# A change to a kernel

A Trainium2 kernel in Tile. Each change is traced through the code before it is run; then its result is given, and at the end why.

## The inputs

From the reference program:

~~~python
D_MODEL = 1024
BATCH = 1
SEQ = 256
DEPTH = 1
MIX_WIDTH = D_MODEL
HEAD_DIM = 64
SWA_Q_HEADS = 8
SWA_KV_HEADS = 2
SWA_GROUP = SWA_Q_HEADS // SWA_KV_HEADS
WINDOW = 128
BLOCK = 128
DIFF_HEADS = 4
DIFF_VDIM = 2 * HEAD_DIM
Q_BLOCK = 128
SWA_Q_COLS = SWA_Q_HEADS * HEAD_DIM
SWA_KV_COLS = SWA_KV_HEADS * HEAD_DIM
DIFF_QK_COLS = DIFF_HEADS * 2 * HEAD_DIM
DIFF_V_COLS = DIFF_HEADS * DIFF_VDIM
IN_COLS = SWA_Q_COLS + 2 * SWA_KV_COLS + 2 * DIFF_QK_COLS + DIFF_V_COLS
SWA_OUT = SWA_Q_HEADS * HEAD_DIM
DIFF_OUT = DIFF_HEADS * DIFF_VDIM
MEM_LEN = 256
CROSS_HEADS = 4
CROSS_HEAD_DIM = D_MODEL // CROSS_HEADS
D_FF = 4 * D_MODEL
ROPE_THETA = 10000.0
NORM_EPS = 1e-5
DEPTH_2 = 2
D_FF_2 = 2816
N_EVEN = (DEPTH_2 + 1) // 2
N_ODD = DEPTH_2 // 2
N_ADA = 9
EPS = 1e-6
NEG_INF = -1e30
CONV_WIDTH = 512
CONV_GROUPS = 8
CONV_TAPS = 3
MLA_HEADS = 8
MLA_NOPE = 64
MLA_ROPE = 32
MLA_V = 64
Q_LORA = 256
KV_LORA = 128
HY_IN = 3 * CONV_WIDTH + Q_LORA + KV_LORA + MLA_ROPE
def setup_inputs(seed=0):
    out = dict(first_inputs(seed))
    for name, value in second_inputs(seed + 1).items():
        if name != "x":
            out[name + "_2"] = value
    return out
def setup_inputs(seed=0):
    import zlib
    import numpy as np
    out = dict(_drawn_inputs(seed))
    spreads = {}
    factors = {'g_mix': 3.006,
     'sinks': 7.919,
     'lambda_q1': 3.711,
     'lambda_k2': 8.0,
     'g_diff': 4.324,
     'g_cross': 8.0,
     'g_mem': 8.0,
     'g_mlp': 3.185,
     'g_final': 2.747,
     'norm_g_2': 5.022,
     'final_g_2': 8.43,
     'hy_q_norm_2': 60.353,
     'hy_kv_norm_2': 64.0,
     'nsa_cmp_pe_2': 57.976,
     'nsa_gate_b_2': 64.0,
     'nsa_cmp_w1_2': 3.115}
    for name, (base, spread) in spreads.items():
        noise = np.random.default_rng([zlib.crc32(name.encode()), seed]).standard_normal(out[name].shape)
        drawn = base * np.exp(spread * noise) if base else spread * noise
        out[name] = __import__('jax').numpy.asarray(drawn.astype(out[name].dtype))
    for name, factor in factors.items():
        out[name] = (out[name] * factor).astype(out[name].dtype)
    return out
~~~

## The kernel

This version passes the check below. Parts that the changes do not touch are left out, as marked.

~~~python
import math
from collections import deque
from contextlib import ExitStack
import numpy as np
import concourse.bass as bass
import concourse.tile as tile
from concourse import mybir
import concourse._compat as _compat
def _warn_once_fixed(msg, *args, **kwargs):
    pass
_compat.warn_once_per_call_stack = _warn_once_fixed
_compat.log.warn_once_per_call_stack = _warn_once_fixed
F = mybir.dt.float32
R = mybir.dt.float32r
# ... lines 15 to 17 left out
OP = mybir.AluOpType
AX = mybir.AxisListType
P = 128
S = 256
D = 1024
KD = D // P
# ... lines 24 to 29 left out
LEAD = 1
HY = 14
NS = 20
# ... lines 33 to 39 stand in the diff
WARM = 13
ADA_FROM = 24
ADA_TO = 90
def _tiles(w):
    K, M = w.shape
    return w.reshape(K // P, P, M // P, P).transpose(0, 2, 1, 3)
def _units(seq):
    T, _, n = seq.shape
    per = 2048 // n
    assert T % per == 0
    u = seq.reshape(T // per, per, P, n).transpose(0, 2, 1, 3)
    return np.ascontiguousarray(u).reshape(T // per, P, per * n)
def pack_pairs(w):
    t = _tiles(w)
    K, M = t.shape[:2]
# ... lines 55 to 77 left out
def layout(i):
# ... lines 79 to 96 left out
    cv = g("w_ckv")[0][:, D:]
# ... lines 98 to 150 left out
def constants():
# ... lines 152 to 164 left out
    kz = np.zeros((P, 32))
# ... lines 166 to 180 left out
    join = lambda xs: np.ascontiguousarray(np.concatenate([x.astype(np.float32) for x in xs], 1))
# ... lines 182 to 184 left out
        self.at, o = {}, 0
# ... lines 186 to 197 left out
        self.fn, self.unit, self.sub, self.raw, self.late, self.more = fn, unit, sub, raw, late, more
# ... lines 199 to 223 left out
class Kernel:
    def __init__(self, tc, ctx, dram, out):
        self.tc, self.nc, self.dram, self.out = tc, tc.nc, dram, out
        pool = lambda n, b, **k: ctx.enter_context(tc.tile_pool(name=n, bufs=b, **k))
        self.const = pool("const", 1)
        self.work = pool("work", 2)
        self.gp = pool("gp", GP)
        self.rawp = pool("rawp", RAW_BUFS)
# ... lines 232 to 240 stand in the diff
        return self.work.tile(shape or [P, S], dt, name=name, tag="t", bufs=9)
    def c(self, name, shape, dt=F):
        return self.const.tile(shape, dt, name=name, tag=name)
    def ps(self, name, shape, tag, bufs=2, dt=F):
        return self.psum.tile(shape, dt, name=name, tag=tag, bufs=bufs)
    def otile(self):
        return self.ps("o", [P, S], "O")
    def act(self, out, in_, func=AF.Copy, **k):
        if func in (AF.Exp, AF.Silu, AF.Sqrt, AF.Sin):
            self.now = func
        return self.nc.scalar.activation(out, in_, func, **k)
# ... lines 252 to 261 left out
    def scaled(self, n, out, in_, scale):
        if n:
# ... lines 264 to 281 stand in the diff
            if s.unit is not None and s.unit not in self.index:
                self.index[s.unit] = len(entries)
                entries.append([(nreg + LEAD, 0) if s.raw else (nreg, 1), s.unit, s.raw, []])
                nreg += not s.raw
            if s.sub is not None:
                e = self.index[s.unit]
                self.subs.append((e, len(entries[e][3])))
                entries[e][3].append(s.sub)
        self.order = sorted(range(len(entries)), key=lambda e: entries[e][0])
        self.entries = entries
        self.live, self.raws, self.next_dma = 0, {}, 0
# ... lines 293 to 300 left out
            t = self.rawp.tile([P, 2048], F, name="raw", tag="raw")
# ... lines 302 to 309 left out
    def pump(self, must, ahead=SPLIT_AHEAD):
        while self.next_split <= must + ahead and self.next_split < len(self.subs):
# ... lines 312 to 317 left out
            hi = self.hp.tile([P, 1024], R, name="whi", tag="whi")
            lo = self.hp.tile([P, 1024], R, name="wlo", tag="wlo")
# ... lines 320 to 338 left out
    def run(self, steps):
        self.stream_init(steps)
        s_i = -1
        for s in steps:
# ... lines 343 to 350 left out
            elif s.sub is not None:
# ... lines 352 to 357 left out
                s.fn(*self.parts.pop(s_i))
                if s.lazy:
                    self.pump(s_i, SPLIT_AHEAD + 1 - s.lazy)
            else:
# ... lines 362 to 368 stand in the diff
        def done(pr, ps, behind=True):
            if st is not None and "rbs" not in st:
                st.setdefault("wait", []).append(lambda: done(pr, ps))
            elif pr == head - 1 and behind:
                st["behind"] = lambda: done(pr, ps, False)
            elif pr < head:
                t = [self.g("un") for _ in range(2)]
                b = [self.w("unb", [P, 1], bufs=4) for _ in range(2)]
                for m in range(2):
                    self.nc.vector.tensor_reduce(b[m], ps[m][:, S:S + 2], AX.X, OP.add)
                    self.nc.vector.tensor_tensor(t[m], ps[m][:, :S], st["rbs"], OP.mult)
                    if not biased:
                        self.act(t[m], t[m], AF.Identity, bias=b[m])
                if biased:
                    biased(pr, t, b)
                else:
                    evac(pr, Two(*t))
            else:
                evac(pr, ps)
        for s0 in range(0, total, sub_tiles):
            def fn(hi, lo, s0=s0):
                for t in range(s0, min(s0 + sub_tiles, total)):
                    pr, r = divmod(t, 2 * kc)
# ... lines 392 to 411 stand in the diff
            steps.append(Step(fn, (name, unit0 + u), (o, o + min(sub_tiles, total - s0) * P)))
        return steps
    def singles(self, name, x, kc, evac, early=False):
        steps, state = [], {}
        order = early_order(kc, KD) if early else [(m, k) for m in range(KD) for k in range(kc)]
        for s0 in range(0, KD * kc, 8):
            def fn(hi, lo, s0=s0):
                for t in range(s0, s0 + 8):
                    m, k = order[t]
                    if k == 0:
                        if early and m < KD // 2:
                            if m % 2 == 0:
# ... lines 424 to 434 stand in the diff
            steps.append(Step(fn, (name, u), (o, o + 1024)))
        for n, s in enumerate(steps[-2:]):
            s.lazy, s.quiet = n + 1, True
        return steps
    def rowsteps(self, name, x, width, evac, unit0=0, nk=8, kk=4, sub_k=2, tags=("mm", "mm")):
        steps, state = [], {}
        for k0 in range(0, nk, sub_k):
            def fn(hi, lo, k0=k0):
                if k0 == 0:
                    state["ps"] = [self.ps("mm", [P, 512], t) for t in tags]
                last = k0 + sub_k == nk
                ks = range(k0, k0 + sub_k)
# ... lines 447 to 454 stand in the diff
            steps.append(Step(fn, (name, unit0 + u), (r * width, (r + sub_k) * width)))
        return steps
    def norm_part(self, st, c, n, xc, gain, dst=None):
# ... lines 458 to 464 stand in the diff
            if i == n - 1 or "first" in st:
                self.flush()
        if c in st.get("keep", ()):
            st["xg", c] = self.g("xg")
            nc.gpsimd.tensor_scalar(st["xg", c], xc, gain(c), None, op0=OP.mult)
        gains = st.get("two")
        for key in ("", "2") if gains else ("",):
            sq = self.t("sq")
            if key:
                self.act(sq, xc, AF.Square, scale=gains(c))
            elif st.get("first") and c % 2:
                nc.vector.tensor_mul(sq, xc, xc)
            else:
                self.act(sq, xc, AF.Square)
            if i == n - 1:
                st["last" + key] = sq
            elif i == 0:
# ... lines 482 to 490 left out
    def norm_sum(self, st, width, eps, tag="O", table=None):
        nc = self.nc
        two = "two" in st
        ps = self.ps("ssum", [P, 4], tag)
# ... lines 495 to 521 left out
    def along(self, out, by):
        for tb in range(2):
            self.mm(out[:, tb * P:tb * P + P], by[:, tb:tb + 1].to_broadcast([P, P]), self.eye)
    def norm_bc(self, st, scale=1.0):
        rb = self.ps("rb", [P, S], "S")
        self.along(rb, st["by"])
        st["rbs"] = self.g("rbs") if st.get("own") else self.w("rbs", [P, S], bufs=1)
        self.act(st["rbs"], rb, scale=scale)
        for f in st.pop("wait", ()):
            f()
    def norm_apply(self, st, gain, shift, c0, c1):
        nc = self.nc
        last = None
        for c in range(c0, c1):
            t = self.t("nt")
            if ("xg", c) in st:
# ... lines 538 to 544 stand in the diff
                nc.vector.scalar_tensor_tensor(*last, op0=OP.add, op1=OP.subtract)
# ... lines 546 to 552 stand in the diff
        quiet = lambda xs: [setattr(x, "quiet", True) for x in xs]
        n1 = Step(lambda: self.norm_sum(st, width, eps, table=table))
        n2 = Step(lambda: self.norm_bc(st))
# ... lines 556 to 564 left out
        at = 2 if head == 2 else 3
        st["shift"] = shift
        if "two" not in st and head == 2:
            st["keep"] = range(KD)
        def times_gain():
            for c in range(KD):
                st["xg", c] = self.g("xg")
                self.nc.gpsimd.tensor_scalar(st["xg", c], self.x[:, c, :], gain(c), None, op0=OP.mult)
        out = gs[:1] + [n1] + ([Step(times_gain)] if head == 3 else []) + gs[1:at] + [n2] + gs[at:e - 1]
        out += [ap[0]] + gs[e - 1:e] + [ap[1], Step(behind)] + list(after) + gs[e:]
        quiet(gs[:e + 2])
        return out
# ... lines 577 to 589 stand in the diff
        steps = []
        M = self.M[l]
        def piece(s, q, n):
            kk, b = divmod(n, 2)
            k = 2 * q + kk
            def fn(raw):
                if k == 0 and b == 0:
                    st["acc", s] = self.w("adacc", [P, D], bufs=2)
                half = st["acc", s][:, b * 512:(b + 1) * 512]
                src = raw[:, n * 512:(n + 1) * 512]
                scale = self.sc[:, k:k + 1]
                if k == 0:
                    self.act(half, src, scale=scale)
                elif k in ADA_DVE:
                    nc.vector.scalar_tensor_tensor(half, src, scale, half, op0=OP.mult, op1=OP.add)
                else:
                    self.act(src, src, scale=scale)
                    nc.gpsimd.tensor_tensor(half, half, src, OP.add)
# ... lines 608 to 614 stand in the diff
                        self.mm(ps[32 * g:32 * g + 32, :], self.Z, st["acc", s][:, jh * 512:(jh + 1) * 512])
                n = P if r < 4 else 64
# ... lines 617 to 620 left out
        def post(r):
            def fn():
# ... lines 623 to 629 stand in the diff
                    if s > 8:
                        continue
                    for jh in range(2):
                        g = (2 * s + jh) % 4
                        nc.vector.tensor_add(M[:, s, 4 * jh:4 * jh + 4], tp[:, :, 32 * g],
                                             self.ada_b[:, l, s, 4 * jh:4 * jh + 4])
                    if s in (1, 4, 7):
                        nc.vector.scalar_tensor_tensor(M[:, s, :], M[:, s, :], 1.0, self.norm_g[:, l, s // 3, :],
                                                       op0=OP.add, op1=OP.mult)
                    elif s in (2, 8):
                        nc.vector.tensor_scalar(M[:, s, :], M[:, s, :], 0.5, None, op0=OP.mult)
            return fn
        for s in range(9):
            for q in range(4):
                steps.append([piece(s, q, n) for n in range(4)])
# ... lines 645 to 648 left out
    def with_ada(self, steps):
        units = self.ada_steps(0) + self.ada_steps(1)
        loud = [n for n, s in enumerate(steps) if s.sub is not None and not s.quiet]
        lo, hi = ADA_FROM, len(loud) - ADA_TO
# ... lines 653 to 664 left out
    def scores(self, q, kz, tag="S", mask="caus"):
        ps = self.ps("sc", [P, 3, P], tag)
        if mask == "caus":
            self.mm(ps[:, 0:3:2, :], self.identb, self.mask[:, 0:3:2, :], start=True, stop=False)
        else:
            self.mm(ps, self.identb, self.mask, start=True, stop=False)
        self.mm(ps[:, 0, :], q[:, :P], kz[:, :P], start=False, stop=True)
        self.mm(ps[:, 1:3, :], q[:, P:], kz, start=False, stop=True)
        return ps
    def softmax(self, ps, sink=None, factor=None, roomy=False):
        nc = self.nc
        nm = self.w("nm", [P, 2], bufs=4)
        ps0, ps1 = ps[:, 0, :], ps[:, 1:3, :].rearrange("p a b -> p (a b)")
        nc.vector.tensor_reduce(nm[:, 0:1], ps0, AX.X, OP.max, negate=True)
        nc.vector.tensor_reduce(nm[:, 1:2], ps1, AX.X, OP.max, negate=True)
# ... lines 680 to 686 stand in the diff
        sm = self.w("sm", [P, 2], bufs=4)
        self.act(p[0], ps0, AF.Exp, bias=nm[:, 0:1], accum_out=sm[:, 0:1])
        self.act(p[1], ps1, AF.Exp, bias=nm[:, 1:2], accum_out=sm[:, 1:2])
        se = None
        if sink is not None:
            se = self.w("se", [P, 2], bufs=4)
            self.act(se, nm, AF.Exp, bias=self.sinks[:, sink:sink + 1])
        return p, sm, se, factor
    def inv_sum(self, sm, se, factor):
        nc = self.nc
        if se is not None:
            nc.vector.tensor_add(sm, sm, se)
        r = self.w("r", [P, 2], bufs=4)
        nc.vector.reciprocal(r, sm)
        if factor is not None:
# ... lines 702 to 710 left out
        ps = self.ps("pT", [P, 3, P], "T")
# ... lines 712 to 719 left out
    def rope(self, ps, C, Sn, perm, scale=None, tag="S"):
        raw = self.g("ra")
        self.act(raw, ps)
        def fin(outs):
            nc = self.nc
            rot = self.ps("rot", [P, S], tag)
            self.mm(rot, perm, raw)
            t1 = self.t("rt1")
            t2 = self.t("rt2")
            for t, a, b in ((t1, raw, C), (t2, rot, Sn)):
                if scale is None:
# ... lines 731 to 733 left out
            for rows, dst in outs:
                nc.vector.tensor_add(dst, t1[rows], t2[rows])
        return fin
    def tables_times(self, n, rbs, scale=None):
        out = [self.g("tab") for _ in range(2)]
        for t, a in zip(out, self.tab[n]):
            if scale is None:
                self.nc.vector.tensor_tensor(t, a, rbs, OP.mult)
            else:
# ... lines 743 to 755 stand in the diff
        self.nc.gpsimd.memset(t[z], 0.0)
        return t
    def load_consts(self):
# ... lines 759 to 761 left out
        self.x = self.c("x", [P, KD, S])
# ... lines 763 to 767 left out
        for c in range(2, KD, 2):
# ... lines 769 to 793 left out
    def late_loads(self):
        nc = self.nc
        rowp = self.c("rowp", [P, ROWP.size])
        self.posi = [self.g("posi", I32) for _ in range(2)]
        nc.sync.dma_start(self.posi[0], self.dram["pos"][:, 0, :])
# ... lines 799 to 802 left out
        for n, e in ((0, 384), (384, 640), (640, 896)):
            t = self.w("mtmp", [P, 384], tag="p", bufs=4)
# ... lines 805 to 811 stand in the diff
    def late_consts(self):
        nc = self.nc
# ... lines 814 to 876 left out
    def first_block(self):
        nc = self.nc
        steps = [Step(self.load_consts)]
        st = {}
        xs = lambda c: self.x[:, c, :]
        gcol = lambda n: (lambda c: self.col(n)[:, c:c + 1])
        st["first"] = True
        st0 = st
        def first_part():
            for c in range(KD):
                self.norm_part(st0, c, KD, xs(c), gcol("g_mix"), self.h_dst0)
# ... lines 888 to 890 left out
        self.h_dst0 = self.h_dst()
        steps.append(Step(first_part))
# ... lines 893 to 905 stand in the diff
            if pr == 0:
                pend["tab"] = self.tables_times(0, st0["rbs"])
                pend[0, 0] = self.rope(ps[:, 0, :], *pend["tab"], self.perm64)
                vt = self.t("vat")
                nc.vector.tensor_tensor(vt, ps[:, 1, :], st0["rbs"], OP.mult)
                pend["v"] = vt
            else:
                for m in range(2):
                    pend[pr, m] = self.rope(ps[:, m, :], *pend["tab"], self.perm64, 0.125 if pr < 5 else None)
        def fin_in(pr):
# ... lines 916 to 922 stand in the diff
                    for tb in range(2):
                        nc.tensor.transpose(tp[:, tb, :], vt[:, tb * P:tb * P + P], self.eye)
                    va[0] = self.g("va")
                    self.copy(va[0], tp.rearrange("p a b -> p (a b)"))
                    return
                for m in range(2):
                    if pr < 3:
                        t = qr[2 * (pr - 1) + m] = self.g("qr")
                        outs = [(al, t)]
                    elif pr < 5:
                        t = qd[2 * (pr - 3) + m] = self.g("qd")
                        outs = [(al, t)]
                    else:
                        hd = 2 * (pr - 5) + m
                        for n in range(2):
                            kd[hd, n] = self.zeroed("kd", n)
# ... lines 939 to 951 left out
        for pr in range(2, 7):
# ... lines 953 to 996 left out
        def dN(hd):
            def fn():
# ... lines 999 to 1002 left out
                p1 = self.scale_p(*df.pop((hd, 1)))
# ... lines 1004 to 1011 left out
        def dP(hd):
            def fn():
# ... lines 1014 to 1022 left out
                od = dall["o"][hd]
# ... lines 1024 to 1032 left out
        def dM():
            s = dall["s"]
            nc.vector.reciprocal(s, dall["r"])
            for hd in range(4):
                od = dall["o"][hd]
# ... lines 1038 to 1040 left out
        def dO(hd):
            def fn():
                tp = self.ps("odT", [P, 2, P], "T")
                od = dall["o"][hd]
# ... lines 1045 to 1054 left out
        ck, cv = {}, {}
        def evac_ck(pr, ps):
            for m in range(2):
                ck[2 * pr + m] = self.g("ck")
                nc.vector.tensor_tensor(ck[2 * pr + m], ps[:, m, :], stm["rbs"], OP.mult)
        def evac_cv(half):
            def fn(tb, ps):
                for n in range(2):
                    t = cv[tb, 2 * half + n] = self.g("cv")
                    self.scaled(n, t, ps[:, n * S:(n + 1) * S], stm["rr"][:, tb:tb + 1])
            return fn
        def residual(st, gate, gain, plain=False):
# ... lines 1067 to 1076 stand in the diff
        steps += merge(rest + self.pairs("w_ck", hms, KD, evac_ck, npairs=4), att)
        csteps = []
# ... lines 1079 to 1085 stand in the diff
        def evac_cq(pr, ps):
            for m in range(2):
                t = cq[2 * pr + m] = self.g("cq")
                nc.vector.scalar_tensor_tensor(t, ps[:, m, :], 1.0 / 16, stc["rbs"], op0=OP.mult, op1=OP.mult)
        cqs = self.pairs("w_cq", h, KD, evac_cq, npairs=4, st=stc)
        xa = {}
        def xS(hd, tb):
            def fn():
                ps = self.ps("sc", [P, S], "S")
                for n in range(2):
                    self.mm(ps, cq[2 * hd + n][:, tb * P:tb * P + P], ck[2 * hd + n], start=n == 0, stop=n == 1)
                nm = self.w("nm", [P, 2], bufs=4)
                nc.vector.tensor_reduce(nm[:, 0:1], ps, AX.X, OP.max, negate=True)
                p = self.w("p", [P, 3 * P], bufs=4)
                sm = self.w("sm", [P, 2], bufs=4)
# ... lines 1101 to 1106 left out
        def xT(hd):
            def fn():
                tp = self.ps("pT", [P, 2, S], "T")
# ... lines 1110 to 1137 left out
        stu = {}
        outs = self.singles("w_co", osrc, KD, residual(stu, None, gcol("g_mlp")), True)
        steps += xatt[2:-2] + merge(outs[:2], xatt[-2:]) + outs[2:]
# ... lines 1141 to 1155 stand in the diff
            st["two"] = gcol("g_final")
            g2 = self.c("g2", [P, KD])
            nc.vector.tensor_mul(g2, self.col("g_final"), M[:, 1, :])
            st["gain"] = lambda c: g2[:, c:c + 1]
        steps += self.normed(stu, mlp, eps=1e-5)
        steps.append(Step(two))
        steps += self.singles("w_down", gsrc, 32, residual(st, None, lambda c: st["gain"](c)))
        self.st = st
        def keep_x(c):
            def fn():
# ... lines 1166 to 1168 left out
                nc.vector.scalar_tensor_tensor(xs(c), xs(c), self.col("g_final")[:, c:c + 1], st["rb1"],
                                               op0=OP.mult, op1=OP.mult)
            return Step(fn, late=2 + c)
        self.keep_x = [keep_x(c) for c in range(KD)]
        return steps
    def ff(self, l, f):
        st, nc = self.st, self.nc
        M = self.M[l]
        s0 = 0 if f == 0 else 6
        first, last = (l, f) == (0, 0), (l, f) == (1, 1)
        gain = lambda c: st["gain"](c) if first else M[:, s0 + 1, c:c + 1]
        nxt = {(0, 0): lambda c: self.M[0][:, 4, c:c + 1], (0, 1): lambda c: self.M[1][:, 1, c:c + 1],
               (1, 0): lambda c: self.M[1][:, 4, c:c + 1],
# ... lines 1182 to 1200 stand in the diff
        steps += self.singles(f"w2_{l}{f}", self.gsrc, 22,
                              self.residual(self.st, lambda m: M[:, s0 + 2, m:m + 1], nxt, plain=last))
        return steps
    def hybrid(self):
        st, nc = self.st, self.nc
        M = self.M[0]
        xs = lambda c: self.x[:, c, :]
        h = self.h_src()
        z, y, cqn, ckvn = {}, {}, {}, {}
        stq, stk = {"own": True}, {"own": True}
        pend, q, kz, v = {}, {}, {}, {}
        def evac_z(pr, ps):
            for m in range(2):
# ... lines 1214 to 1220 left out
                elif i == 3:
                    pend["kr"] = self.rope(src, *self.tab[1], self.permM)
                else:
                    c, b = divmod(i - 4, 3)
                    if b == 0:
# ... lines 1226 to 1232 stand in the diff
                        a = self.t("ca")
                        cw = lambda j: self.col("conv")[:, 4 * j + c:4 * j + c + 1]
                        nc.vector.tensor_scalar(a, vp, cw(2), None, op0=OP.mult)
                        for j in (1, 2):
# ... lines 1237 to 1245 stand in the diff
            t = self.g("krr")
            pend.pop("kr")([(slice(0, P), t)])
            for hd in range(8):
# ... lines 1249 to 1258 stand in the diff
        small = lambda: (self.norm_sum(stq, 256, 1e-6), self.norm_sum(stk, 128, 1e-6, "S", AF.Exp))
        def bc():
            self.norm_bc(stq, scale)
            self.norm_bc(stk)
            pend["tab"] = self.tables_times(1, stq["rbs"])
# ... lines 1264 to 1267 left out
        def evac_q(pr, ps):
            if pr == 0:
                q.update({hd: self.g("q") for hd in range(8)})
            for m in range(2):
                if pr == 0:
                    pend[m] = self.rope(ps[:, m, :], *pend["tab"], self.permM, tag="SO"[m])
                else:
                    for e in range(2):
                        rows = slice(64 * e, 64 * e + 64)
                        nc.vector.tensor_tensor(q[4 * pr - 4 + 2 * m + e][0:64], ps[rows, m, :], stq["rbs"][rows],
                                                OP.mult)
        def fin_q(m):
            return Step(lambda: pend.pop(m)([(slice(32 * j, 32 * j + 32), q[4 * m + j][64:96]) for j in range(4)]),
                        late=0.9)
        def evac_k(pr, ps):
            for m in range(2):
# ... lines 1284 to 1297 stand in the diff
        ukv.append(Step(fn_v, ("hy_ukv", 0), (512, 1024)))
        uq = self.pairs("hy_uq", qsrc, 2, evac_q, npairs=3, tags=("mm", "T"))
        steps += uq[:1] + [fin_q(0), fin_q(1)] + zr[:1] + uq[1:] + zr[1:2] + ukv
        at, sw = [], {}
        def mS(hd):
            def fn():
                ps = self.scores(q[hd][0:96], kz[hd][0:96])
# ... lines 1305 to 1314 left out
        def mP(hd):
            def fn():
# ... lines 1317 to 1320 left out
                self.pv(sw["o"][64 * e:64 * e + 64, :], vv(0), vv(1), sw.pop(hd))
                if e == 1:
# ... lines 1323 to 1329 stand in the diff
        steps += merge(at[:-HY], zr[2:]) + merge(at[-HY:], outs[:2]) + outs[2:]
        return steps
    def nsa(self):
        st, nc = self.st, self.nc
        M = self.M[1]
        xs = lambda c: self.x[:, c, :]
        h = self.h_src()
        kb, kz, q, vt, o = {}, {}, {}, {}, {}
        cmp = {}
        def evac_in(pr, ps):
            if pr == 0:
                for m in range(2):
                    t = kb[m] = [self.g("kb"), self.g("kb")]
# ... lines 1343 to 1358 left out
        gate = {}
# ... lines 1360 to 1404 left out
            ps = self.ps("kc", [P, 32], "S")
# ... lines 1406 to 1453 left out
        def cT(half):
            def fn():
                s = cmp.pop(("p", half))
                tp = self.ps("cT", [P, 2, P], "T")
# ... lines 1458 to 1477 left out
        def nP(j, g, b):
            def fn():
# ... lines 1480 to 1483 left out
                if g == 1 and b == 1:
                    self.mm(sw["o"], cmp["v"][j % 4 // 2][:, j % 2, :], cmp["pT", j // 4], start=False)
# ... lines 1486 to 1490 left out
        def first(n):
# ... lines 1492 to 1494 left out
            for r, f in zip(NCMP[n // 16], (cS, cN, cT)):
                if n % 16 == r:
                    out.append(f(n // 16))
            return out
        att = rounds(32, first, lambda n: [nN(*items[n])], lambda n: [nT(*items[n])], lambda n: [nP(*items[n])],
                     lags=NLAGS)
# ... lines 1501 to 1507 stand in the diff
        steps += att[:-NS] + merge(att[-NS:], outs[:2]) + outs[2:]
        return steps
    def finish(self):
        st, nc = self.st, self.nc
        st["keep"] = range(3)
        gain = lambda c: self.col("final_g")[:, c:c + 1]
        def fn():
            rb = self.ps("rb", [P, S], "S")
            self.along(rb, st["by"])
            rbs = self.g("rbs")
            self.act(rbs, rb)
            for c in (4, 6, 0, 2):
                for n in (c, c + 1):
                    if ("xg", n) in st:
                        nc.gpsimd.tensor_tensor(self.x[:, n, :], st["xg", n], rbs, OP.mult)
# ... lines 1523 to 1534 left out
    out, held = [], []
# ... lines 1536 to 1543 left out
        held = [h for h in held if h[0] > 0]
# ... lines 1545 to 1570 left out
~~~

## The check

Each version is built for the chip and then run in the instruction-level simulator with its race detector on. The run must end, and the outputs must be finite and agree with the reference within bounds. A version can fail by a data race, a semaphore race, a deadlock, NaN or inf, wrong values, a read of memory that it has not written, or a refusal by the build. The simulator fills memory that was never written with NaN and refuses most reads of bytes that still belong to an earlier tile. Tile gives a tile its slot at its first write; tiles of one tag take their slots in the order in which the code first writes them, while other ready work may be reordered; a deadlock over slots is found when the kernel is built.

## Change 1, to the kernel above

~~~diff
--- before.py
+++ after.py
@@ -33,7 +33,9 @@
 ADA_DVE = ()
 ADA_LAGS = (0, 0, 1, 1, 3, 4)
 ADA_GAP = 2
-GP = 64
+GP = 32
+PAIRED = {"un", "posi", "mem", "kz", "ra", "tab", "qr", "qd", "kd", "vd", "ck", "cv", "cq", "xpT", "od", "q", "k", "v",
+          "kb", "xg", "vcz", "p0", "cu"}
 NFILL = (0, 1, 4, 5, 10, 13)
 NCMP = (2, 3, 5), (1, 3, 5)
 NLAGS = (0, 1, 4, 6)
@@ -232,9 +234,23 @@
         self.hp = pool("hp", SPLIT_BUFS)
         self.psum = pool("psum", 2, space=bass.MemoryType.PSUM)
         self.flip, self.now = 0, None
+        self.half = {}
         self.deferred, self.behind = [], None
     def g(self, name, dt=F, shape=None):
-        return self.gp.tile(shape or [P, S], dt, name=name, tag="g")
+        key = (name if name in PAIRED else "", dt)
+        t = self.half.pop(key, None)
+        n = 1
+        if t is None:
+            n = 0
+            t = self.half[key] = self.gp.tile([P, 2, S], dt, name=name, tag="g")
+        ap = t[:, n, :]
+        if shape:
+            names = " ".join(f"d{i}" for i in range(len(shape) - 1))
+            ap = ap.rearrange(f"p ({names}) -> p {names}", **{f"d{i}": x for i, x in enumerate(shape[1:])})
+        return ap
+    def two(self, name):
+        t = self.gp.tile([P, 2, S], R, name=name, tag="g")
+        return t[:, 0, :], t[:, 1, :], t.rearrange("p a b -> p (a b)")
     def w(self, name, shape, dt=F, tag=None, bufs=2):
         return self.work.tile(shape, dt, name=name, tag=tag or name, bufs=bufs)
     def t(self, name, shape=None, dt=F):
@@ -264,18 +280,30 @@
             self.nc.vector.tensor_scalar(out, in_, scale, None, op0=OP.mult)
         else:
             self.act(out, in_, scale=scale)
+    def summed(self, ps):
+        t = self.t("ft")
+        self.act(t, ps[:, 0, :])
+        self.nc.vector.tensor_add(t, ps[:, 1, :], t)
+        return t
     def split(self, hi, lo, src):
         self.act(hi, src)
         self.nc.vector.tensor_tensor(lo, src, hi.bitcast(F), OP.subtract)
     def mm(self, out, lhsT, rhs, start=True, stop=True):
         self.nc.tensor.matmul(out, lhsT, rhs, start=start, stop=stop, skip_group_check=True)
-    def mm3(self, out, w, x, start, stop, swap=False):
+    def mm3(self, out, w, x, start, stop):
         (wh, wl), (xh, xl) = w, x
-        prod = [(wh, xh), (wh, xl), (wl, xh)]
-        if swap:
-            prod = [(xh, wh), (xh, wl), (xl, wh)]
-        for n, (l, r) in enumerate(prod):
+        for n, (l, r) in enumerate([(xh, wh), (xh, wl), (xl, wh)]):
             self.mm(out, l, r, start=start and n == 0, stop=stop and n == 2)
+    def mm3w(self, out, w, x, start, stop):
+        (wh, wl), (xh, xl) = w, x
+        for n, (l, r) in enumerate([(wh, xh), (wh, xl), (wl, xh)]):
+            self.mm(out, l, r, start=start and n == 0, stop=stop and n == 2)
+    def mm2(self, out, w, x, start, stop):
+        (wh, wl), (xh, _, both) = w, x[:3]
+        self.mm(out.rearrange("p a b -> p (a b)"), wh, both, start=start, stop=False)
+        self.mm(out[:, self.hi_at(x), :], wl, xh, start=False, stop=stop)
+    def hi_at(self, x):
+        return 1 if len(x) > 3 else 0
     def stream_init(self, steps):
         entries, nreg, self.index, self.subs = [], 0, {}, []
         for s in steps:
@@ -362,7 +390,7 @@
                 s.fn()
         assert self.next_dma == len(self.entries) and not self.raws
     def pairs(self, name, x, kc, evac, unit0=0, npairs=None, st=None, head=0, tags=("mm", "mm"),
-              biased=None):
+              biased=None, wide=False):
         steps, state = [], {}
         sub_tiles = 8
         total = npairs * kc * 2
@@ -392,20 +420,24 @@
                     k, m = divmod(r, 2)
                     o = (t - s0) * P
                     w = (hi[:, o:o + P], lo[:, o:o + P])
-                    xh, xl = x[0](k), x[1](k)
-                    fl = dict(start=k == 0, stop=k == kc - 1)
+                    xh, xl = x(k)[:2]
                     if pr < head:
                         if r == 0:
                             state["ps"] = [self.ps("mm", [P, 512], "mm"), self.ps("mmt", [P, 512], "T")]
                         o = state["ps"][m]
-                        xs = self.h[0][:, k, :]
+                        xs = self.h[:, k, S:]
                         self.mm(o[:, :S + 2], w[0], xs, start=k == 0, stop=False)
                         self.mm(o[:, :S], w[0], xl, start=False, stop=False)
                         self.mm(o[:, :S + 2], w[1], xs, start=False, stop=k == kc - 1)
                     else:
-                        if r == 0:
+                        if r == 0 and wide:
+                            state["ps"] = [self.ps("mm", [P, 2, S], "mm"), self.ps("mm", [P, 2, S], "T")]
+                        elif r == 0:
                             state["ps"] = self.ps("mm", [P, 2, S], tags[pr % 2])
-                        self.mm3(state["ps"][:, m, :], w, (xh, xl), start=r == 0, stop=k == kc - 1)
+                        if wide:
+                            self.mm2(state["ps"][m], w, x(k), start=k == 0, stop=k == kc - 1)
+                        else:
+                            self.mm3w(state["ps"][:, m, :], w, (xh, xl), start=r == 0, stop=k == kc - 1)
                     if r == 2 * kc - 1:
                         done(pr, state["ps"])
             u, o = divmod(s0 * P, 2048)
@@ -424,11 +456,14 @@
                                 state["two"] = self.ps("mm", [P, 2, S], "mm")
                             state[m] = state["two"][:, m % 2, :]
                         else:
-                            state[m] = self.ps("mm", [P, S], "S" if early else "mm")
+                            state[m] = self.ps("mm", [P, S], "S") if early else self.ps("mm", [P, 2, S], "mm")
                     o = (t - s0) * P
                     first = k == 0 and not (early and m < KD // 2 and m % 2)
-                    self.mm3(state[m], (hi[:, o:o + P], lo[:, o:o + P]), (x[0](k), x[1](k)),
-                             start=first, stop=k == kc - 1)
+                    w = (hi[:, o:o + P], lo[:, o:o + P])
+                    if early:
+                        self.mm3w(state[m], w, x(k)[:2], start=first, stop=k == kc - 1)
+                    else:
+                        self.mm2(state[m], w, x(k), start=first, stop=k == kc - 1)
                     if k == kc - 1:
                         evac(m, state.pop(m))
             u, o = divmod(s0 * P, 2048)
@@ -447,8 +482,9 @@
                 for k, tb in [(k, tb) for tb in range(2) for k in ks] if last else [(k, tb) for k in ks for tb in range(2)]:
                     o = (k - k0) * width
                     t = slice(tb * P, tb * P + P)
+                    xh, xl = x(k)[:2]
                     self.mm3(state["ps"][tb][:, :width], (hi[:, o:o + width], lo[:, o:o + width]),
-                             (x[0](k)[:, t], x[1](k)[:, t]), start=k == 0, stop=k == nk - 1, swap=True)
+                             (xh[:, t], xl[:, t]), start=k == 0, stop=k == nk - 1)
                     if k == nk - 1:
                         evac(tb, state["ps"][tb])
             u, r = divmod(k0, kk)
@@ -458,7 +494,7 @@
         nc = self.nc
         i = st["i"] = st.get("i", -1) + 1
         if dst is not None:
-            hi, lo = dst(c)
+            hi, lo = dst(c)[:2]
             self.act(hi, xc, AF.Copy, scale=gain(c))
             self.deferred.append(lambda: nc.vector.scalar_tensor_tensor(
                 lo, xc, gain(c), hi.bitcast(F), op0=OP.mult, op1=OP.subtract))
@@ -538,7 +574,7 @@
                 nc.gpsimd.tensor_tensor(t, st.pop(("xg", c)), st["rbs"], OP.mult)
             else:
                 nc.vector.scalar_tensor_tensor(t, self.x[:, c, :], gain(c), st["rbs"], op0=OP.mult, op1=OP.mult)
-            hi, lo = self.h[0][:, c, :S], self.h[1][:, c, :]
+            hi, lo = self.h_part(c)[:2]
             sh = shift(c)
             self.act(hi, t, AF.Identity, bias=sh)
             if last:
@@ -546,7 +582,7 @@
             last = (lo, t, sh, hi.bitcast(F))
         nc.vector.scalar_tensor_tensor(*last, op0=OP.add, op1=OP.subtract)
     def shift_cols(self, sh):
-        hi, lo = self.h[0][:, :, S], self.h[0][:, :, S + 1]
+        hi, lo = self.h[:, :, 2 * S], self.h[:, :, 2 * S + 1]
         self.act(hi, sh)
         self.nc.vector.tensor_tensor(lo, sh, hi.bitcast(F), OP.subtract)
     def normed(self, st, gs, width=D, eps=1e-6, gain=None, shift=None, head=0, table=None, after=()):
@@ -577,13 +613,13 @@
     def h_dst(self):
         def dst(c):
             if c == 0:
-                hi = self.work.tile([P, KD, S + 2], R, name="hhi", tag="hhi", bufs=1)
-                lo = self.work.tile([P, KD, S], R, name="hlo", tag="hlo", bufs=1)
-                self.h = (hi, lo)
-            return self.h[0][:, c, :S], self.h[1][:, c, :]
+                self.h = self.work.tile([P, KD, 2 * S + 2], R, name="h", tag="h", bufs=1)
+            return self.h_part(c)
         return dst
+    def h_part(self, c):
+        return self.h[:, c, S:2 * S], self.h[:, c, :S], self.h[:, c, :2 * S], None
     def h_src(self):
-        return (lambda k: self.h[0][:, k, :S], lambda k: self.h[1][:, k, :])
+        return self.h_part
     def ada_steps(self, l):
         nc = self.nc
         st = {}
@@ -608,7 +644,7 @@
             return Step(fn, (f"ada{l}", 4 * s + q), raw=True, more=n < 3)
         def rows(r):
             def fn():
-                ps = self.ps("ada", [P, 512], "T")
+                ps = self.ps("ada", [P, 512], "O")
                 for s in (2 * r, 2 * r + 1):
                     for jh in range(2) if s < 9 else ():
                         g = (2 * s + jh) % 4
@@ -623,7 +659,7 @@
                 M.have.update((2 * r, 2 * r + 1))
                 n = P if r < 4 else 64
                 sb = st["sb"]
-                tp = self.ps("adat", [P, 4, P], "T")
+                tp = self.ps("adat", [P, 4, P], "O")
                 for c in range(4):
                     nc.tensor.transpose(tp[:, c, :n], sb[c // 2][:n, c % 2 * P:c % 2 * P + P], self.eye[:n, :n])
                 for s in (2 * r, 2 * r + 1):
@@ -680,7 +716,7 @@
         if sink is not None:
             nc.vector.tensor_scalar(nm, nm, self.nsinks[:, sink:sink + 1], None, op0=OP.min)
         if roomy:
-            p = self.g("p0")[:, :P], self.g("p1")
+            p = self.g("p0")[:, :P], self.g("p0")
         else:
             p = self.w("p", [P, 3 * P], bufs=4)
             p = p[:, :P], p[:, P:]
@@ -743,13 +779,14 @@
                 self.nc.vector.scalar_tensor_tensor(t, a, scale, rbs, op0=OP.mult, op1=OP.mult)
         return out
     def split_out(self, ps, name, scale=None):
-        hi, lo = self.g(name + "h", R), self.g(name + "l", R)
+        pair = self.two(name)
+        hi, lo = pair[:2]
         if scale is None:
             self.split(hi, lo, ps)
         else:
             self.act(hi, ps, AF.Copy, scale=scale)
             self.nc.vector.scalar_tensor_tensor(lo, ps, scale, hi.bitcast(F), op0=OP.mult, op1=OP.subtract)
-        return hi, lo
+        return pair
     def zeroed(self, name, keep):
         t = self.g(name)
         z = slice(64, 128) if keep == 0 else slice(0, 64)
@@ -805,7 +842,7 @@
             nc.sync.dma_start(t[:, :e - n], self.dram["cstb"][:, n:e])
             self.mtmp.append((t, n, e))
         nc.sync.dma_start(self.posi[1], self.dram["pos"][:, 1, :])
-        self.mem = [self.g(f"mem{c}") for c in range(KD)]
+        self.mem = [self.g("mem") for c in range(KD)]
         for c in range(KD):
             nc.sync.dma_start(self.mem[c], self.dram["memT"][:, c, :])
         self.issue()
@@ -893,13 +930,13 @@
         h = self.h_src()
         hm = {}
         def mdst(c):
-            hm[c] = (self.g(f"hmh{c}", R), self.g(f"hml{c}", R))
+            hm[c] = self.two("hm")
             return hm[c]
         stm = {"own": True}
         mparts = [Step(lambda c=c: self.norm_part(stm, c, KD, self.mem[c], gcol("g_mem"), mdst)) for c in range(KD)]
         msum = Step(lambda: self.norm_sum(stm, D, 1e-5, table=AF.Exp))
         mbc = Step(lambda: (self.norm_bc(stm), self.more_tables()))
-        hms = (lambda k: hm[k][0], lambda k: hm[k][1])
+        hms = lambda k: hm[k]
         qr, kz, va, qd, kd, vd = {}, {}, {}, {}, {}, {}
         pend = {}
         def evac_in(pr, ps):
@@ -916,7 +953,7 @@
             def fn():
                 al = slice(0, P)
                 if pr == 0:
-                    kz[0], kz[1] = self.zeroed("kz0", 0), self.zeroed("kz1", 1)
+                    kz[0], kz[1] = self.zeroed("kz", 0), self.zeroed("kz", 1)
                     pend.pop((0, 0))([(slice(0, 64), kz[0][0:64]), (slice(64, P), kz[1][64:P])])
                     tp = self.ps("vaT", [P, 2, P], "T")
                     vt = pend.pop("v")
@@ -1067,10 +1104,11 @@
             dst = None if plain else self.h_dst()
             def evac(m, ps):
                 xc = self.x[:, m, :]
-                if gate is None:
-                    nc.vector.tensor_add(xc, ps, xc)
-                else:
-                    nc.vector.scalar_tensor_tensor(xc, ps, gate(m), xc, op0=OP.mult, op1=OP.add)
+                for part in (ps,) if len(ps.shape) == 2 else (ps[:, 0, :], ps[:, 1, :]):
+                    if gate is None:
+                        nc.vector.tensor_add(xc, part, xc)
+                    else:
+                        nc.vector.scalar_tensor_tensor(xc, part, gate(m), xc, op0=OP.mult, op1=OP.add)
                 self.norm_part(st, m, KD, xc, gain, dst)
             return evac
         self.residual = residual
@@ -1079,7 +1117,7 @@
         for half in range(2):
             csteps += self.rowsteps("w_cv", hms, 512, evac_cv(half), unit0=2 * half)
         stc = {}
-        osrc = (lambda k: o[k][0], lambda k: o[k][1])
+        osrc = lambda k: o[k]
         outs = self.singles("w_out", osrc, KD, self.residual(stc, None, gcol("g_cross")), True)
         steps += merge(csteps[:6], datt) + csteps[6:7] + dend[:1] + csteps[7:] + dend[1:2] + merge(outs[:2], dend[2:]) + outs[2:]
         cq = {}
@@ -1141,15 +1179,14 @@
         gg = {}
         def evac_up(pr, ps):
             for m in range(2):
-                t = self.t("ft")
-                nc.vector.scalar_tensor_tensor(t, ps[:, m, :], 0.0, stu["rbs"], op0=OP.max, op1=OP.mult)
+                t = self.summed(ps[m])
+                nc.vector.scalar_tensor_tensor(t, t, 0.0, stu["rbs"], op0=OP.max, op1=OP.mult)
                 self.act(t, t, AF.Square)
-                gh, gl = self.g("gh", R), self.g("gl", R)
-                self.deferred.append(lambda gh=gh, gl=gl, t=t: self.split(gh, gl, t))
-                gg[2 * pr + m] = (gh, gl)
-        gsrc = (lambda k: gg[k][0], lambda k: gg[k][1])
+                g = gg[2 * pr + m] = self.two("gg")
+                self.deferred.append(lambda g=g, t=t: self.split(g[0], g[1], t))
+        gsrc = lambda k: gg[k]
         self.gg, self.gsrc = gg, gsrc
-        mlp = self.pairs("w_up", h, KD, evac_up, npairs=16, st=stu)
+        mlp = self.pairs("w_up", h, KD, evac_up, npairs=16, st=stu, wide=True)
         M = self.M[0]
         st = {}
         def two():
@@ -1182,19 +1219,19 @@
                (1, 1): lambda c: self.col("final_g")[:, c:c + 1]}[l, f]
         gg = self.gg
         def evac(pr, ps, b=None):
-            s = self.t("ft")
             if b:
+                s = self.t("ft")
                 self.act(s, ps[0], AF.Silu, bias=b[0])
                 nc.vector.scalar_tensor_tensor(s, ps[1], b[1], s, op0=OP.add, op1=OP.mult)
             else:
-                self.act(s, ps[:, 0, :], AF.Silu)
-                nc.vector.tensor_mul(s, ps[:, 1, :], s)
-            gh, gl = self.g("gh", R), self.g("gl", R)
-            self.deferred.append(lambda: self.split(gh, gl, s))
-            gg[pr] = (gh, gl)
+                s = self.summed(ps[0])
+                self.act(s, s, AF.Silu)
+                nc.vector.tensor_mul(s, self.summed(ps[1]), s)
+            g = gg[pr] = self.two("gg")
+            self.deferred.append(lambda: self.split(g[0], g[1], s))
         head = 3 if first else 2
         gs = self.pairs(f"w13_{l}{f}", self.h_src(), KD, evac, npairs=22, st=st, head=head,
-                        biased=evac)
+                        biased=evac, wide=True)
         steps = self.normed(st, gs, D, 1e-5 if first else 1e-6, gain, lambda: M[:, s0, :], head, AF.Silu,
                             self.keep_x if first else ())
         self.st = {}
@@ -1226,7 +1263,7 @@
                         t = z["u"] = self.g("cu")
                         self.act(t, src)
                     elif b == 1:
-                        t = z["v"] = self.g("cvv")
+                        t = z["v"] = self.g("cu")
                         nc.vector.tensor_mul(t, src, z["u"])
                     else:
                         vp = z["v"]
@@ -1237,9 +1274,8 @@
                             nc.vector.scalar_tensor_tensor(a[:, j:], vp[:, :S - j], cw(2 - j), a[:, j:],
                                                            op0=OP.mult, op1=OP.add)
                         nc.vector.tensor_mul(a, src, a)
-                        hi, lo = self.g("yh", R), self.g("yl", R)
-                        self.split(hi, lo, a)
-                        y[c] = (hi, lo)
+                        y[c] = self.two("y")
+                        self.split(y[c][0], y[c][1], a)
         scale = 96 ** -0.5
         zs = self.pairs("hy_in", h, KD, evac_z, npairs=8, st=st, head=2)
         def kr_fin():
@@ -1249,10 +1285,10 @@
                 kz[hd] = self.g("k")
                 nc.gpsimd.tensor_copy(kz[hd][64:96], t[64:96])
         def qdst(c):
-            cqn[c] = (self.g("cqh", R), self.g("cql", R))
+            cqn[c] = self.two("cqn")
             return cqn[c]
         def kdst(c):
-            ckvn[c] = (self.g("ckh", R), self.g("ckl", R))
+            ckvn[c] = self.two("ckvn")
             return ckvn[c]
         steps = self.normed(st, zs, D, 1e-6, lambda c: M[:, 4, c:c + 1], lambda: M[:, 3, :], 2)
         i6, i8, i10 = (steps.index(zs[n]) for n in (6, 8, 10))
@@ -1284,14 +1320,14 @@
                 for e in range(2):
                     rows = slice(64 * e, 64 * e + 64)
                     nc.vector.tensor_tensor(kz[4 * pr + 2 * m + e][0:64], ps[rows, m, :], stk["rbs"][rows], OP.mult)
-        qsrc = (lambda k: cqn[k][0], lambda k: cqn[k][1])
-        ksrc = (lambda k: ckvn[k][0], lambda k: ckvn[k][1])
+        qsrc = lambda k: cqn[k]
+        ksrc = lambda k: ckvn[k]
         ukv = self.pairs("hy_ukv", ksrc, 1, evac_k, npairs=2, tags=("mm", "T"))
         def fn_v(hi, lo):
             for tb in range(2):
                 ps = self.ps("mm", [P, 512], ("O", "mm")[tb])
                 t = slice(tb * P, tb * P + P)
-                self.mm3(ps, (hi[:, :512], lo[:, :512]), (ksrc[0](0)[:, t], ksrc[1](0)[:, t]), True, True, swap=True)
+                self.mm3(ps, (hi[:, :512], lo[:, :512]), (ckvn[0][0][:, t], ckvn[0][1][:, t]), True, True)
                 v[tb] = [self.g("v"), self.g("v")]
                 for n in range(2):
                     self.scaled(n, v[tb][n], ps[:, n * S:(n + 1) * S], stk["rr"][:, tb:tb + 1])
@@ -1323,7 +1359,7 @@
                     y[4 + hd // 2] = self.split_out(sw["o"], "o")
             return Step(fn)
         at = rounds(8, lambda n: [mS(n)], lambda n: [mN(n)], lambda n: [mT(n)], lambda n: [mP(n)])
-        ysrc = (lambda k: y[k][0], lambda k: y[k][1])
+        ysrc = lambda k: y[k]
         self.st = {}
         outs = self.singles("hy_out", ysrc, KD, self.residual(self.st, lambda m: M[:, 5, m:m + 1],
                                                               lambda c: M[:, 7, c:c + 1]), True)
@@ -1501,7 +1537,7 @@
         steps = self.normed(st, ins[:5], D, 1e-6, lambda c: M[:, 4, c:c + 1], lambda: M[:, 3, :], 2, AF.Silu)
         steps += ins[5:6] + vs[:2] + [cmp1(0)] + vs[2:3] + [cmp1(1)] + vs[3:] + [cmp2(0), cmp2(1)]
         steps += [Step(gates), Step(cmp3, late=1)]
-        osrc = (lambda k: o[k][0], lambda k: o[k][1])
+        osrc = lambda k: o[k]
         self.st = {}
         outs = self.singles("nsa_out", osrc, KD, self.residual(self.st, lambda m: M[:, 5, m:m + 1],
                                                                lambda c: M[:, 7, c:c + 1]), True)
~~~

### Trace

1. The hunks, in order.
 - `GP` goes from 64 to 32, and `PAIRED` and `self.half` are added. `g()` now hands out halves of `[P, 2, S]` tiles of tag "g", and `two()` hands out a whole one.
 - `summed`, `mm3` (always swapped), `mm3w`, `mm2` and `hi_at` are added or altered.
 - `pairs` gets `wide`, with one "mm" bank and one "T" bank per pair. Late `singles` use `[P, 2, S]`.
 - `rowsteps`, `norm_part`, `norm_apply` and `shift_cols` use the merged `h` tile, `[P, KD, 2S+2]`, with lo first.
 - The `ada` and `adat` tiles move from PSUM tag "T" to "O".
 - The softmax "p0" pair, `split_out`, "mem", "hm", "kz", the residual evac, `evac_up`, the `ff` evac, "cu", "y", "cqn", "ckvn" and the source lambdas follow these forms.

2. Sizes. The old tag "g" slot is 256 × 4 = 1024 bytes, times 64 = 65536 bytes. The new slot is 2048 bytes, times 32 = 65536 bytes. The old `hhi` and `hlo` take 8×258×4 + 8×256×4 = 16448 bytes, and the new `h` takes 8×514×4 = 16448 bytes. No growth.

3. Does `mm2` compute the same product? For `h_part` the tuple is (hi, lo, both, None). `both` is `h[:, c, :2 * S]`, so part 0 receives wh·lo and part 1 receives wh·hi. `hi_at` gives 1, so wl·hi is added to part 1. For `two()` the length is 3, hi comes first, and `hi_at` gives 0. `summed` or the two-part residual adds both parts. The output is 512 fp32, one 2 KiB bank, which the Trainium skill's PSUM page gives as the limit of one matmul.
 The first `mm2` has `start` at k = 0 and covers the whole bank, so no later column is left with a stale bit. It closes.

4. Do the head pairs read the right columns? `xs = self.h[:, k, S:]` spans columns 256 to 513, which are hi and the two shift columns. `shift_cols` writes 512 and 513. `ps[m][:, S:S + 2]` reads output columns 256 and 257, as written. Correct.

5. Are the operands of `summed` legal? ScalarE copies `ps[:, 0, :]` into SBUF. VectorE then adds one PSUM input and one SBUF input, so only one tensor input is in PSUM. The residual's two `tensor_add` calls each have one PSUM input too. Legal.

6. PSUM tags. "mm", "T", "S" and "O" with two slots each make eight banks. A wide pair takes one "mm" and one "T"; two pairs fill both. `norm_bc` needs "S" and `norm_sum` needs "O", so a pair waiting for `rbs` does not block them. The `ada` tiles in "O" are evacuated by their own steps and need no later "O" tile. No cycle shows here.

7. Closures. In `ff`, `g` and `s` are locals of each `evac` call. In `evac_up`, both are bound as defaults. `if b:` tests a list of two. Nothing is lost.

8. Now the lifetime of the halves. `g` does `t = self.half.pop(key, None)`; if that is None it makes a tile and stores it in `self.half[key]`, so the second half goes to the next call under the same key, however late. The only other line that touches `self.half` is the one that creates it. Tile releases a tile when all its accessors are done, both halves included. Question: does any key have an odd count of calls before a point that needs every slot?

9. Where is the pool full? `evac_up` runs for `npairs=16` with m in 0 and 1 and makes `gg[2 * pr + m] = self.two("gg")`: 32 tiles, `gg[0]` to `gg[31]`. `singles("w_down", gsrc, 32, ...)` is not early, so its order is m outer and k inner. For m = 0 it reads `gg[0]` to `gg[31]`; for m = 7 it reads them all again. So all 32 are alive at once: 32 slots of 32. The old code had 32 × 2 = 64 of 64, which agrees with the old constant, and shows that nothing else of the tag may stay alive across that span.

10. Counts in the first block, by key:
 - "posi" has 2 calls and "mem" has 8; both are even.
 - "kz" has 2. "qr" and "qd" have 4 each.
 - "kd" is made in `for n in range(2)` for each of four heads, 8 in all.
 - "tab" has 2 in `tables_times`. "ck" has 8 and "cq" has 8.
 - The unnamed key gets `va` once and `stm`'s own `rbs` once. Other calls may stand in left-out lines, so this key is left undecided.

11. "ra" is next. `rope` does `raw = self.g("ra")` once per call. In `evac_in`, pr = 0 calls it once: `pend[0, 0] = self.rope(ps[:, 0, :], ...)`. The other half of that pair is the value tile `vat`, with no rope. For every other pr the loop `for m in range(2)` calls it twice.
 `fin_in` uses pr 1 and 2 for `qr`, 3 and 4 for `qd`, and `hd = 2 * (pr - 5) + m` for the four heads of `kd`, thus pr 5 and 6. `for pr in range(2, 7)` agrees. The count is 1 + 6 × 2 = 13, odd.

12. By hand: tile 1 holds (pr 0) and (pr 1, m 0); tile 2 holds (pr 1, m 1) and (pr 2, m 0); tile 6 holds (pr 5, m 1) and (pr 6, m 0). Tile 7 holds (pr 6, m 1) in half 0, and `self.half[("ra", F)]` keeps half 1 open. The next printed call is in `hybrid`: `pend["kr"] = self.rope(src, *self.tab[1], self.permM)`. The cross attention, `w_up` and `w_down` print no rope. A call to `g("ra")` in a left-out line could alter the parity; none is printed.

13. Consequence. Tile 7 takes its slot at its first write, in the first block, and cannot be released before the hybrid writes and reads half 1. That leaves 31 slots for `gg`. `gg[31]` must wait for a release.
 Can any of `gg[0]` to `gg[30]` go early? Their last readers are at m = 7 of `w_down`. The "mm" tag has two slots, so m = 2 needs the evacuation of m = 0, which needs the product with `gg[31]`. So no. Can tile 7 go early? Its second half is written from the hybrid's projection, which reads `h` made from x after `w_down` and the first `ff`. So no. The wait is circular: `gg[31]` waits for tile 7, tile 7 for the hybrid, the hybrid for `w_down`, and `w_down` for `gg[31]`.

14. Weighing. The arithmetic, banks and operands of the wide matmul hold up. The slot cycle needs 33 live tiles in 32 slots on every schedule, and it is met while slots are given out, before any value is computed. The forecast is a deadlock over tag "g" found at the build; the doubt that remains is an unseen "ra" call.

Verdict before the run: it deadlocks (chance of passing: 10 in 100).

### Result

The version deadlocked.

~~~text
DeadlockException: Deadlock detected!
Tile raw_4007 (needed by I-4008, InstDMACopy from kernel.py::331) is waiting for a slot of tag 'raw' (without tag= or offset=, a tile's tag is its name) of pool 'rawp' (bufs=4); all of that tag's slots are held by raw_3806, raw_3866, raw_3930, raw_3936.
Tile gg_3991 (needed by I-4011, InstActivation from kernel.py::267) is waiting for a slot of tag 'g' of pool 'gp' (bufs=32); all of that tag's slots are held by gg_2988, gg_2994, gg_3057, gg_3063, gg_3130, gg_3136, gg_3196, gg_3202, gg_3260, gg_3266, gg_3326, gg_3332, gg_3396, gg_3402, gg_3460, gg_3466, gg_3526, gg_3532, gg_3589, gg_3595, gg_3655, gg_3661, gg_3725, gg_3731, gg_3789, gg_3795, gg_3855, gg_3861, gg_3919, gg_3925, gg_3985, ra_918.
If the tiles on a line above must be live at the same time, raise bufs= for their tag or give some of them another tag.
  line 1602, in kernel: with tile.TileContext(nc) as tc:
~~~

## Trying a fix

Steps 12 and 13 found it: `ra_918` is the half-used seventh tile, the other 31 of 32 holders are `gg`, and `gg_3991` is the last gate tile. `raw_4007` only queues behind. Both unpaired `rope` calls must discard their open half, so that later calls pair evenly.

~~~diff
--- before.py
+++ after.py
@@ -944,4 +944,5 @@
                 pend["tab"] = self.tables_times(0, st0["rbs"])
                 pend[0, 0] = self.rope(ps[:, 0, :], *pend["tab"], self.perm64)
+                self.half.pop(("ra", F), None)
                 vt = self.t("vat")
                 nc.vector.tensor_tensor(vt, ps[:, 1, :], st0["rbs"], OP.mult)
@@ -1258,4 +1259,5 @@
                 elif i == 3:
                     pend["kr"] = self.rope(src, *self.tab[1], self.permM)
+                    self.half.pop(("ra", F), None)
                 else:
                     c, b = divmod(i - 4, 3)
~~~

The first block then uses one lone "ra" tile and six full pairs, all released before `w_down`, so 32 `gg` tiles fit exactly. The hybrid's pair for `evac_q` stays whole. Live tiles should not increase. An unnamed half may stay open after the hybrid, but `ff` needs only 22 `gg` slots. Risk remains in unseen calls and in later faults that the build never reached. Chance of passing: 77 in 100.

The patched version passed the check.

The run confirms that the two discarded halves together remove the deadlock, in the simulator's check and not on a chip. The patch cures the fault and gives up only two shared halves. The "must" for both calls is unproven by this run. By the printed code a discard after the second "ra" of pr = 6 would also keep the hybrid from taking the open half. "Gate tile" is wrong: `evac_up` applies `op0=OP.max` and `AF.Square`, with no gate.

## Why change 1 failed

The deciding rule comes from the code and the message: a slot stays held until every use of its tile, both halves, is done, and `g()` gives a kept half to the next call under the same key, however late.

Before the change each call of `g()` took a tile of its own, so an odd number of "ra" calls left nothing open.

On a chip. The build stops while the instructions are being ordered, so no program exists and nothing reaches a chip.

The trace in hindsight. The forecast was right. Steps 11 to 13 decided it, and the deciding steps hold.

The result settles the doubt of step 14 over an unseen "ra" call that would even the count: an `ra` tile still held its slot. It also shows that the unnamed key, left undecided in step 10, held no slot at the stop. Step 6 on the `ada` tiles rested partly on left-out evacuation lines, and the place of the hybrid after `ff` in step 13 on a caller that is not printed. The patched version passed with the wide matmul, the merged `h` and the new PSUM tags in place, which bears out the first part of step 14's weighing for the check.

To carry over. When a change lets two requests share one pool tile, count the requests per key up to each point where the pool must be full: an odd count leaves a half open, and if a later request takes it, the slot stays held until that user is done. An even count is not enough either where the two users of one tile finish far apart.
